# A change to a kernel

A Trainium2 kernel in raw Bass. Each change is traced through the code before it is run; then its result is given, and at the end why.

## The inputs

From the reference program:

~~~python
D_MODEL = 1024
BATCH = 1
SEQ = 256
DEPTH = 2
MLA_HEADS = 16
MLA_Q_RANK = 384
MLA_KV_RANK = 256
MLA_NOPE = 64
MLA_ROPE = 32
MLA_QK = MLA_NOPE + MLA_ROPE
MLA_V = 64
ROPE_THETA = 10000.0
Q_BLOCK = 128
GLA_HEADS = 4
GLA_DK = D_MODEL // 2 // GLA_HEADS
GLA_DV = D_MODEL // GLA_HEADS
GLA_GATE_RANK = 16
GLA_TAU = 16.0
GLA_CHUNK = 64
PEER_HEADS = 8
PEER_NKEYS = 128
PEER_EXPERTS = PEER_NKEYS * PEER_NKEYS
PEER_QDIM = 128
PEER_HALF = PEER_QDIM // 2
PEER_TOPK = 16
PEER_BLOCK = 128
NORM_EPS = 1e-6
N_MLA = (DEPTH + 1) // 2
N_GLA = DEPTH // 2
DEPTH_2 = 1
CHUNK = 64
D_CONV = 1024
CONV_WIDTH = 3
HEAD_DIM = 64
N_HEADS = 16
D_ATT = N_HEADS * HEAD_DIM
N_GROUPS = 4
EXPERTS_PER_GROUP = 8
N_EXPERTS = N_GROUPS * EXPERTS_PER_GROUP
TOP_K = 2
D_EXPERT = 512
MOE_BLOCK = 256
EPS = 1e-6
SPLITS = (D_CONV, D_CONV, D_CONV, D_ATT, D_ATT, D_ATT, N_HEADS, D_MODEL, D_MODEL)
D_IN_PROJ = sum(SPLITS)
_drawn_inputs = setup_inputs
def setup_inputs(seed=0):
    out = dict(first_inputs(seed))
    for name, value in second_inputs(seed + 1).items():
        if name != "x":
            out[name + "_2"] = value
    return out
def setup_inputs(seed=0):
    import zlib
    import numpy as np
    out = dict(_drawn_inputs(seed))
    spreads = {}
    factors = {'gla_b_g': 3.02, 'conv_b_2': 4.092, 'norm_final_g_2': 2.881}
    for name, (base, spread) in spreads.items():
        noise = np.random.default_rng([zlib.crc32(name.encode()), seed]).standard_normal(out[name].shape)
        drawn = base * np.exp(spread * noise) if base else spread * noise
        out[name] = __import__('jax').numpy.asarray(drawn.astype(out[name].dtype))
    for name, factor in factors.items():
        out[name] = (out[name] * factor).astype(out[name].dtype)
    return out
~~~

## The kernel

This version passes the check below. Parts that the changes do not touch are left out, as marked.

~~~python
import numpy as np
import concourse.bass as bass
from concourse import mybir
from contextlib import ExitStack
P = 128
S, D = 256, 1024
NT = S // P
KD = D // P
BANK = 512
EPS = 1e-6
NEG = -1e30
QR, KVR, ROPE, NOPE, DV = 384, 256, 32, 64, 64
H, QK = 16, NOPE + ROPE
HALF = ROPE // 2
GH, GDK, GDV, GR, CH = 4, 128, 256, 16, 64
TAU = 16.0
PH, PK, NKEYS = 8, 16, 128
NEXP = NKEYS * NKEYS
FH, FD = 16, 64
# ... lines 20 to 23 left out
NW = 3
# ... lines 25 to 34 left out
def attention_jobs(t):
    jobs = [f"S{t}_0", f"S{t}_1"]
    for g in range(H // 2):
        jobs.append(f"T{t}_{g}")
        if g + 2 < H // 2:
# ... lines 40 to 49 stand in the diff
        return ["x0", "x1", "q", "k", "v0", "v1", "r0", "r1", "low", "gate", "kd", "at", "kv00", "kv01", "kv10",
                "kv11", "o0", "o1", "oT0", "oT1", "out0", "out1"]
    if stage == "mix":
# ... lines 53 to 75 stand in the diff
    if stage == "route":
        return ["exp"]
    if stage == "gla":
        return ["exp", "ln", "eb", "ekd"]
# ... lines 80 to 92 stand in the diff
        for name in lists(*key):
            n += 1
            out[key + (name,)] = n
    return out
JOB = number(stage_jobs)
STEP = {kind: number(lambda s, v, kind=kind: stage_steps(kind, s, v)) for kind in ("dve", "act")}
# ... lines 99 to 114 left out
        for key in beside:
# ... lines 116 to 121 left out
class Rows:
# ... lines 123 to 130 left out
    def upto(self, job):
        self.until(ROW_TARGET[job - 1])
    def part(self, job, i, n):
        at = ROW_TARGET[job - 2]
# ... lines 135 to 138 left out
    def two(w, names, c0=0):
# ... lines 140 to 161 left out
def build(nc, a, out):
    f32, i32, u32 = mybir.dt.float32, mybir.dt.int32, mybir.dt.uint32
    ALU, ACT, AX = mybir.AluOpType, mybir.ActivationFunctionType, mybir.AxisListType
    X = AX.X
    ctx = ExitStack()
    with ctx:
        def sb(name, shape, dt=f32):
            return ctx.enter_context(nc.sbuf_tensor(name, shape, dt))
        def sem(name):
# ... lines 171 to 179 stand in the diff
        iota64 = sb("iota64", [P, SLOTS])
        inv_freq = sb("inv_freq", [P, HALF])
        pos_i = sb("pos_i", [P, NT], i32)
        lat_gain = sb("lat_gain", [P, QR + KVR])
        qn_gain = sb("qn_gain", [P, QK])
        kn_gain = sb("kn_gain", [P, QK])
        on_gain = sb("on_gain", [P, GDV])
        b_gate = sb("b_gate", [P, GH])
        w_g2 = sb("w_g2", [GR, GH * GDK])
# ... lines 189 to 192 left out
        small = sb("small", [P, 256])
# ... lines 194 to 197 left out
        kept = sb("kept", [P, 6144])
        work = sb("work", [P, 8960])
# ... lines 200 to 206 left out
        psum = ctx.enter_context(nc.psum_tensor("psum", [P, 8, BANK], f32))
        def carve(region, at, *shape):
            n = int(np.prod(shape))
            v = region[:, at:at + n]
            if len(shape) == 2:
                v = v.rearrange("p (a b) -> p a b", a=shape[0])
            if len(shape) == 3:
                v = v.rearrange("p (a b c) -> p a b c", a=shape[0], b=shape[1])
            return v
        xn = carve(work, 0, D)
        xT = carve(work, 1024, KD, P)
        m_lat, m_cT = carve(work, 2048, QR + KVR + ROPE), carve(work, 2720, 5, P)
        m_q, m_k = carve(work, 3360, H, QK), carve(work, 4896, H, QK)
        m_qT = carve(work, 6432, H, P)
# ... lines 221 to 227 stand in the diff
        k_V = carve(kept, 4096, NT, D)
        r_S = carve(work, 2048, 2 * PH, NKEYS)
        r_t = carve(work, 2048, PH, PK * PK)
        r_c = carve(work, 4096, PH, PK * PK)
# ... lines 232 to 249 left out
        g_mid = carve(kept, 0, GH, GDV)
        g_state = carve(kept, 1024, GH, GDV)
        x_xT = carve(work, 0, KD, S)
        x_z = carve(work, 2048, KD, S + 2)
        x_q, x_k = carve(work, 4112, KD, S), carve(work, 6160, KD, S)
        x_v = carve(rows, 8192, NT, D)
        x_oT = carve(rows, 10240, KD, S)
        x_cum, x_f = diag[:, 2:4, :].rearrange("p a b -> p (a b)"), carve(kept, 3072, S)
        x_cc, x_cb = carve(rows, 0, KD, S), carve(rows, 2048, KD, S)
# ... lines 259 to 264 stand in the diff
        e_xT = carve(work, 2048, KD, P)
        e_X = carve(work, 3072, 2, D)
        e_P = carve(work, 5120, NT, P)
        e_Pw = carve(work, 5376, NT, P)
        e_PwT = carve(work, 5632, NT, P)
        e_silu = carve(rows, 15360, F)
        e_act = carve(work, 6144, F)
        e_actT = carve(kept, 0, F // P, 2 * SLOTS)
        e_y = carve(work, 6656, D)
# ... lines 274 to 286 left out
        const_ready = sem("const_ready")
        loaded = sem("loaded")
        weights = [sem(f"weights{i}") for i in range(NW)]
        filled = sem("filled")
        emptied = sem("emptied")
        dve_step = sem("dve_step")
        act_step = sem("act_step")
# ... lines 294 to 313 left out
        e_y_read = sem("e_y_read")
        e_done = sem("e_done")
        fin_ready = sem("fin_ready")
        stored = sem("stored")
# ... lines 318 to 325 stand in the diff
            if what[:-1].endswith("_gain"):
                return a[what.split("_")[0] + "_norm_g"][int(what[-1]):int(what[-1]) + 1, :].to_broadcast([P, D])
            if what == "mix_gain":
                return a["norm_mix_g_2"].to_broadcast([P, D])
            if what == "moe_gain":
                return a["norm_ffn_g_2"].to_broadcast([P, D])
# ... lines 332 to 344 left out
        def e_slot(s):
            if s < NW:
                base = ring[:, s, :]
            else:
                base = rows[:, (s - NW) * KD * BANK:(s - NW + 1) * KD * BANK]
# ... lines 350 to 353 left out
        def _(sp):
# ... lines 355 to 369 left out
            for n, (key, (what, c0, cols, last)) in enumerate(PIECES):
                if n >= NW:
                    old_key, old = PIECES[n - NW]
                    sp.wait_ge(emptied, JOB[old_key + (old[3],)])
                sp.dma_start(piece_view(n), piece_source(what, c0, cols)).then_inc(weights[n % NW], 16)
            sp.wait_ge(emptied, JOB[("moe", 0, "r1")])
            sp.dma_start(fin_gain, a["norm_final_g_2"].to_broadcast([P, D])).then_inc(fin_ready, 16)
# ... lines 377 to 390 left out
            sp.wait_ge(dve_step, STEP["dve"][("moe", 0, "keys")])
            most = sp.value_load(e_cnt_i[0:1, 0:1], min_val=0, max_val=S)
# ... lines 393 to 395 left out
                        load_pair(r, i, r * PAIRS + i)
            sp.wait_ge(fin_ready, 17)
            sp.dma_start(out.rearrange("(t p) d -> p t d", p=P), e_out).then_inc(stored, 16)
            sp.wait_ge(stored, 16)
# ... lines 400 to 406 stand in the diff
            for j in range(HALF):
# ... lines 408 to 418 stand in the diff
            second = rows[:, 0:CH]
            pool.affine_select(out=chunk_causal[:], in_=chunk_causal[:], compare_op=ALU.is_ge, fill=0.0, base=0,
                               pattern=[[1, CH]], channel_multiplier=-1)
            pool.affine_select(out=second, in_=ones[:, 0:CH], compare_op=ALU.is_ge, fill=0.0, base=CH,
                               pattern=[[1, CH]], channel_multiplier=-1).then_inc(const_ready, 1)
            pool.wait_ge(const_ready, 2)
            pool.affine_select(out=second, in_=second, compare_op=ALU.is_ge, fill=0.0, base=-CH,
                               pattern=[[0, CH]], channel_multiplier=1).then_inc(const_ready, 1)
            pool.wait_ge(const_ready, 3)
            pool.tensor_tensor(chunk_causal[:], chunk_causal[:], second, ALU.add).then_inc(const_ready, 1)
            def fetch_u(n):
                g, r = n // P, n % P
                if r == 0:
                    pool.wait_ge(dve_step, STEP["dve"][("route", g, "ready")])
# ... lines 433 to 450 left out
        def _(dve):
            links = [0]
            def link(ins):
                links[0] += 1
                ins.then_inc(dve_link, 1)
                dve.wait_ge(dve_link, links[0])
            def V(name, key):
                dve.sem_inc(dve_step, 1)
                done_names.append(key + (name,))
# ... lines 460 to 462 left out
            def got(key, name):
                last_got[0] = JOB[key + (name,)]
                rows_done.upto(last_got[0] - 1)
                dve.wait_ge(emptied, last_got[0])
            def act_got(key, name, job):
                rows_done.upto(JOB[key + (job,)])
                dve.wait_ge(act_step, STEP["act"][key + (name,)])
            def part(i, n):
                rows_done.part(last_got[0], i, n)
            def rstd(col, n, count):
                s = small[:, col:col + n]
                link(V_.tensor_scalar(s, s, 1.0 / count, EPS, ALU.mult, ALU.add))
                y, half = small[:, 80:80 + n], small[:, 100:100 + n]
# ... lines 476 to 482 left out
            def norm(src, dst, gain):
                link(V_.tensor_tensor_reduce(out=dst, in0=src, in1=src, scale=1.0, scalar=0.0, op0=ALU.mult,
                                             op1=ALU.add, accum_out=small[:, 0:1]))
                rstd(0, 1, D)
                link(V_.scalar_tensor_tensor(dst, src, small[:, 0:1], gain, ALU.mult, ALU.mult))
            piece = [0]
            def gain_piece():
                n = next(i for i in range(piece[0], len(PIECES)) if "gain" in PIECES[i][1][0])
# ... lines 491 to 519 stand in the diff
                V("xn", key)
                tr, pf = m_trig, small[:, 16:17]
                ang, kk = tr[:, 0, :], tr[:, 1, :]
                link(V_.tensor_copy(pf, pos_i[:, t:t + 1]))
                link(V_.tensor_scalar(ang, inv_freq[:], pf, None, ALU.mult))
                link(V_.tensor_scalar(kk, ang, float(1 / (2 * np.pi)), 0.0, ALU.mult, ALU.add))
# ... lines 526 to 540 left out
                for c, (o, n) in enumerate(((0, QR), (QR, KVR))):
                    link(V_.tensor_tensor_reduce(out=m_q.rearrange("p h d -> p (h d)")[:, 0:n], in0=m_lat[:, o:o + n], in1=m_lat[:, o:o + n],
                                                 scale=1.0, scalar=0.0, op0=ALU.mult, op1=ALU.add,
                                                 accum_out=small[:, 2 + c:3 + c]))
# ... lines 545 to 554 left out
                for i, (x, g) in enumerate(((m_q, qn_gain), (m_k, kn_gain))):
# ... lines 556 to 564 left out
                    link(V_.tensor_tensor(x, x, g[:].unsqueeze(1).to_broadcast([P, H, QK]), ALU.mult))
                    x1, x2 = x[:, :, NOPE:NOPE + HALF], x[:, :, NOPE + HALF:QK]
# ... lines 567 to 569 left out
                    V_.tensor_tensor(t3, x2, cos, ALU.mult)
                    link(V_.tensor_tensor(t4, x1, sin, ALU.mult))
                    V_.tensor_tensor(x1, t1, t2, ALU.subtract)
                    link(V_.tensor_tensor(x2, t3, t4, ALU.add))
# ... lines 574 to 580 stand in the diff
            def top16(vals, idxs, src):
                link(V_.max(vals[:, 0:8], src))
                link(V_.max_index(idxs[:, 0:8], vals[:, 0:8], src))
                link(V_.match_replace(src, vals[:, 0:8], src, -3e38))
                link(V_.max(vals[:, 8:16], src))
                link(V_.max_index(idxs[:, 8:16], vals[:, 8:16], src))
            def route(v):
# ... lines 588 to 632 left out
                den = small[:, 40:40 + PH]
# ... lines 634 to 637 left out
            def row(n):
                if n >= P + LAG and (n - LAG) % P == 0:
                    add_experts((n - LAG) // P - 1)
                if n < NU:
# ... lines 642 to 644 left out
                    V_.tensor_tensor_reduce(out=u, in0=u, in1=px[:, g % 2, :], scale=1.0, scalar=0.0, op0=ALU.mult,
                                            op1=ALU.add, accum_out=hid[:, r:r + 1]).then_inc(u_used, 1)
# ... lines 647 to 652 left out
            rows_done = Rows(row)
# ... lines 654 to 661 left out
            def gla(t):
# ... lines 663 to 671 left out
                dve.wait_ge(act_step, STEP["act"][key + ("ln",)])
# ... lines 673 to 681 left out
                dve.wait_ge(act_step, STEP["act"][key + ("eb",)])
# ... lines 683 to 686 left out
                dve.wait_ge(act_step, STEP["act"][key + ("ekd",)])
# ... lines 688 to 701 left out
                o3 = g_o.rearrange("p (h v) -> p h v", h=GH)
# ... lines 703 to 723 left out
            def mix(v):
# ... lines 725 to 734 left out
                for c in range(KD):
                    link(V_.tensor_scalar(x_cc[:, c, :], x_z[:, c, 0:S], conv_w[:, 0, c:c + 1], conv_b[:, c:c + 1], ALU.mult, ALU.add))
                    for i in (1, 2):
                        link(V_.scalar_tensor_tensor(x_cc[:, c, :], x_z[:, c, i:i + S], conv_w[:, i, c:c + 1], x_cc[:, c, :],
                                                     ALU.mult, ALU.add))
                got(key, "f")
                link(V_.scalar_tensor_tensor(x_nf_(), x_f[0:FH], -1.0, x_f[0:FH], ALU.mult, ALU.max))
                V("abs", key)
                act_got(key, "ln", "f")
                link(V_.scalar_tensor_tensor(x_f[0:FH], x_f[0:FH], 0.0, x_nf_(), ALU.min, ALU.subtract))
                link(V_.tensor_tensor_scan(x_cum[0:FH, 0:P], ones[0:FH, :], x_f[0:FH, 0:P], 0.0, ALU.mult, ALU.add))
                link(V_.tensor_tensor_scan(x_cum[0:FH, P:S], ones[0:FH, :], x_f[0:FH, P:S], x_cum[0:FH, P - 1:P],
# ... lines 747 to 754 stand in the diff
                V_.tensor_tensor(x_yc, x_yc, x_gc, ALU.mult)
                link(V_.tensor_tensor(x_ya, x_ya, x_ga, ALU.mult))
                link(V_.tensor_tensor(x_yc, x_yc, x_ya, ALU.add))
                V("m", key)
                got(key, "o11")
                link(V_.tensor_tensor(h[:, :, :], h[:, :, :], x_v, ALU.add))
                V("resid", key)
            def x_nf_():
                return x_xn[0:FH, 0:S]
            def moe(v):
# ... lines 765 to 773 left out
                mx, den, gv = small[:, 60:62], small[:, 62:64], small[:, 64:66]
# ... lines 775 to 832 left out
                def pair(r, i, n):
# ... lines 834 to 845 left out
                    V_.tensor_tensor(e_act, e_silu, psum[:, 7, :], ALU.mult).then_inc(e_act_ready, 1)
# ... lines 847 to 859 left out
            dve.wait_ge(const_ready, 4)
# ... lines 861 to 873 left out
        def _(act):
            A_ = nc.scalar
            done_jobs, done_steps, links = [], [], [0]
            def empty(key, name, *moves):
                act.wait_ge(filled, JOB[key + (name,)])
                for dst, src, func, scale, bias in moves:
                    last = A_.activation(dst, src, func, scale=scale, bias=bias) if bias is not None else \
                        A_.activation(dst, src, func, scale=scale)
                last.then_inc(emptied, 1)
                done_jobs.append(key + (name,))
                if name != "gate":
                    rows_done.upto(JOB[key + (name,)])
            def copy(key, name, dst, cols=None, scale=1.0, func=ACT.Copy, parts=P):
                src = job_bank(key, name)
                if cols is not None:
                    src = src[:, 0:cols]
                src = src[0:parts]
                n = len(dst.shape)
                if n == 3:
                    src = src.rearrange("p (a b) -> p a b", a=dst.shape[1])
                empty(key, name, (dst, src, func, scale, None))
            def seen(key, name):
                act.wait_ge(dve_step, STEP["dve"][key + (name,)])
            def A(name, key, last):
                last.then_inc(act_step, 1)
                done_steps.append(key + (name,))
            def link(ins):
# ... lines 901 to 928 stand in the diff
                    copy(key, f"x{i}", xT[:, 4 * i:4 * i + 4, :])
                seen(key, "cos_arg")
                A("trig", key, A_.activation(m_trig[:, 2:4, :], m_trig[:, 0:2, :], ACT.Sin))
                copy(key, "down0", m_lat[:, 0:BANK])
                copy(key, "down1", m_lat[:, BANK:], QR + KVR + ROPE - BANK)
                copy(key, "cq", m_cT[:, 0:3, :], 3 * P)
                copy(key, "ckv", m_cT[:, 3:5, :], 2 * P)
                for i in range(3):
                    copy(key, f"q{i}", m_q.rearrange("p h d -> p (h d)")[:, i * BANK:(i + 1) * BANK])
                for i in range(4):
                    src = job_bank(key, f"kv{i}").rearrange("p (h d) -> p h d", h=4)
                    vdst = k_V[:, t, i * 4 * DV:(i + 1) * 4 * DV].rearrange("p (h d) -> p h d", h=4)
                    empty(key, f"kv{i}", (m_k[:, 4 * i:4 * i + 4, 0:NOPE], src[:, :, 0:NOPE], ACT.Copy, 1.0, None),
                          (vdst, src[:, :, NOPE:], ACT.Copy, 1.0, None))
                for i in range(4):
# ... lines 944 to 950 stand in the diff
                key = ("route", v)
                for i in range(2):
                    copy(key, f"x{i}", xT[:, 4 * i:4 * i + 4, :])
                for i in range(2):
                    copy(key, f"q{i}", r_qT[:, 4 * i:4 * i + 4, :])
                for i in range(4):
                    halves = r_S.rearrange("p (h c) n -> p h c n", c=2)
                    copy(key, f"s{i}", halves[:, 4 * (i // 2):4 * (i // 2) + 4, i % 2, :])
                seen(key, "shift")
                A("exp", key, A_.activation(gate[:, v % 2, :], gate[:, v % 2, :], ACT.Exp))
            def row(n):
                if n >= BLK and n % BLK == 0 and n <= NU:
# ... lines 963 to 965 left out
                    A_.activation(gel[:, c], hid[:, c], ACT.Gelu).then_inc(gelu_ready, 1)
                n -= LAG
                if n >= 0:
# ... lines 969 to 972 left out
                    A_.activation(diag[:, n % DIAGS, :], ident[:], ACT.Copy, scale=wgt[:, n % P:n % P + 1]).then_inc(diag_ready, 1)
            rows_done = Rows(row)
            def gla(t):
# ... lines 976 to 990 left out
                act.wait_ge(act_step, STEP["act"][key + ("exp",)])
# ... lines 992 to 997 left out
                for hh in range(GH):
                    for c in range(2):
                        cs = slice(c * CH, (c + 1) * CH)
                        last = A_.activation(g_kd[:, hh, cs], g_b[:, hh, cs], ACT.Exp, scale=-1.0,
                                             bias=g_b[:, hh, (c + 1) * CH - 1:(c + 1) * CH])
# ... lines 1003 to 1015 left out
            def mix(v):
# ... lines 1017 to 1023 left out
                for i in range(2):
                    for t in range(NT):
                        copy(key, f"v{i}{t}", x_v[:, t, i * BANK:(i + 1) * BANK])
                empty(key, "f", (x_f[0:FH], job_bank(key, "f")[0:FH, 0:S], ACT.Identity, 1.0, b_forget[:, :]))
                seen(key, "abs")
                nf = x_xn[0:FH, 0:S]
                A("exp", key, A_.activation(nf, nf, ACT.Exp, scale=-1.0))
                act.wait_ge(act_step, STEP["act"][key + ("exp",)])
                A("ln", key, A_.activation(nf, nf, ACT.Ln, bias=1.0))
                for m, dst in (("gc", x_gc), ("ga", x_ga)):
# ... lines 1034 to 1040 stand in the diff
                        copy(key, f"{m}{i}", dst[:, 2 * i:2 * i + 2, :])
                for i in range(2):
                    for t in range(NT):
                        copy(key, f"o{i}{t}", x_v[:, t, i * BANK:(i + 1) * BANK])
            def moe(v):
                key = ("moe", 0)
                for t in range(NT):
                    if t:
                        act.wait_ge(filled, JOB[key + ("x10",)])
                    for i in range(2):
                        copy(key, f"x{t}{i}", e_X[:, t, :].rearrange("p (k n) -> p k n", k=KD)[:, 4 * i:4 * i + 4, :])
                for t in range(NT):
                    copy(key, f"r{t}", e_lg[:, t, :], NG + NE)
                seen(key, "gshift")
                g4, e8 = e_pg[:, :, 0:NG], e_pe
                A("gexp", key, A_.activation(g4, g4, ACT.Exp))
# ... lines 1057 to 1063 stand in the diff
                        A_.activation(e_xT[:, 4 * q:4 * q + 4, :], psum[:, 4 + q, :].rearrange("p (a b) -> p a b", a=4),
                                      ACT.Copy).then_inc(e_X_read, 1)
                    act.wait_ge(e_gu_filled, 2 * n + 1)
                    A_.activation(e_silu, psum[:, 6, :], ACT.Silu).then_inc(e_silu_ready, 1)
                    act.wait_ge(e_turned, 2 * n + 3)
                    A_.activation(e_PwT, psum[:, 4, 0:NT * P].rearrange("p (a b) -> p a b", a=NT), ACT.Copy).then_inc(e_turned_read, 1)
                    act.wait_ge(e_turned, 2 * n + 4)
                    A_.activation(e_actT, psum[:, 6, :].rearrange("p (a b) -> p a b", a=F // P), ACT.Copy).then_inc(e_turned_read, 1)
                    for c in range(2):
                        act.wait_ge(e_y_filled, 2 * n + c + 1)
                        A_.activation(e_y[:, c * BANK:(c + 1) * BANK], psum[:, 4 + c, :], ACT.Copy).then_inc(e_y_read, 1)
                act.wait_ge(dve_step, STEP["dve"][key + ("keys",)])
# ... lines 1076 to 1083 left out
            act.wait_ge(const_ready, 4)
# ... lines 1085 to 1096 left out
        def _(pe):
            mm, tp = nc.tensor.matmul, nc.tensor.transpose
            done_jobs, piece = [], [0]
            def seen(key, name):
                pe.wait_ge(dve_step, STEP["dve"][key + (name,)])
            def got(key, name):
                pe.wait_ge(emptied, JOB[key + (name,)])
            def open_bank(key, name):
                n = JOB[key + (name,)]
                if n > NB:
                    pe.wait_ge(emptied, n - NB)
                return job_bank(key, name)
            def close(key, name, last):
                last.then_inc(filled, 1)
# ... lines 1111 to 1119 left out
            def transposes(key, name, sources):
                bank, at = open_bank(key, name), 0
                for s in sources:
                    parts, n = s.shape[1], s.shape[0]
                    last = tp(bank[0:parts, at:at + n], s, ident[0:n, 0:n])
                    at += n
                close(key, name, last)
            def chunks(x, i):
                return [x[:, c * P:(c + 1) * P] for c in range(4 * i, 4 * i + 4)]
            def project(key, name, lhs, rhs, kn, cols):
                bank = open_bank(key, name)
                for k in range(kn):
                    last = mm(bank[:, 0:cols], lhs(k), rhs(k), start=k == 0, stop=k == kn - 1)
                close(key, name, last)
            def project_T(key, name, w, cols, x, n):
                bank = open_bank(key, name)
                for i, c0 in enumerate(cols):
                    for k in range(KD):
# ... lines 1138 to 1153 stand in the diff
                    got(key, f"T{t}_{g}")
                    bank = open_bank(key, f"O{t}_{g}")
# ... lines 1156 to 1165 stand in the diff
                for i in range(2):
                    transposes(key, f"x{i}", chunks(xn, i))
                got(key, "x1")
                for i, cols in enumerate((BANK, QR + KVR + ROPE - BANK)):
                    w = next_piece()
                    project(key, f"down{i}", lambda k: xT[:, k, :], lambda k: w[:, k, :], KD, cols)
                seen(key, "lat")
# ... lines 1173 to 1175 left out
                for i in range(3):
                    w = next_piece()
                    project(key, f"q{i}", lambda k: m_cT[:, k, :], lambda k: w[:, k, :], QR // P, BANK)
                got(key, "ckv")
                for i in range(4):
                    w = next_piece()
                    project(key, f"kv{i}", lambda k: m_cT[:, 3 + k, :], lambda k: w[:, k, :], KVR // P, BANK)
                seen(key, "qk")
                for i in range(4):
                    transposes(key, f"qT{i}", [m_q[:, hh, :] for hh in range(4 * i, 4 * i + 4)])
# ... lines 1186 to 1195 stand in the diff
            def route(v):
                key, b = ("route", v), v % 2
                seen(key, "xn")
                for i in range(2):
                    transposes(key, f"x{i}", chunks(px[:, b, :], i))
                got(key, "x1")
# ... lines 1202 to 1204 left out
                for i in range(4):
                    bank = open_bank(key, f"s{i}")
                    for j in range(4):
                        hh, c = 4 * (i // 2) + j, i % 2
                        half = slice(c * 64, (c + 1) * 64)
# ... lines 1210 to 1224 left out
            rows_done = Rows(row)
            def gla(t):
# ... lines 1227 to 1236 left out
                w, bank = next_piece(), open_bank(key, "low")
# ... lines 1238 to 1241 left out
                bank = open_bank(key, "gate")
# ... lines 1243 to 1247 left out
                bank = open_bank(key, "at")
# ... lines 1249 to 1254 left out
                for c in range(2):
                    cs = slice(c * CH, (c + 1) * CH)
                    for i in range(2):
                        bank = open_bank(key, f"kv{c}{i}")
                        for e in range(2):
                            hh = 2 * i + e
# ... lines 1261 to 1264 left out
                for i in range(2):
                    bank = open_bank(key, f"o{i}")
                    for e in range(2):
                        hh = 2 * i + e
# ... lines 1269 to 1281 left out
            def mix(v):
# ... lines 1283 to 1295 left out
                for i in range(2):
                    w = next_piece()
                    for t in range(NT):
                        project(key, f"v{i}{t}", lambda k: x_xT[:, k, t * P:(t + 1) * P], lambda k: w[:, k, :], KD, BANK)
                w, bank = next_piece(), open_bank(key, "f")
                for k in range(KD):
                    last = mm(bank[0:FH, 0:S], w[:, k, :], x_xT[:, k, :], start=k == 0, stop=k == KD - 1)
                close(key, "f", last)
                for m in ("gc", "ga"):
                    pair_T(m, x_xT)
# ... lines 1306 to 1322 stand in the diff
                    w = next_piece()
                    for t in range(NT):
                        project(key, f"o{i}{t}", lambda k: x_yc[:, k, t * P:(t + 1) * P], lambda k: w[:, k, :], KD, BANK)
            def moe(v):
                key = ("moe", 0)
                for t in range(NT):
                    seen(key, f"xn{t}")
# ... lines 1330 to 1336 left out
                seen(key, "picked")
                bank = open_bank(key, "rank")
                mm(bank[:, 0:NE], before[:], e_A[:, 0, :], start=True, stop=True)
                mm(bank[:, NE:2 * NE], ones[:], e_A[:, 0, :], start=True, stop=False)
                mm(bank[:, NE:2 * NE], before[:], e_A[:, 1, :], start=False, stop=True)
                mm(bank[:, 2 * NE:3 * NE], ones[:], e_A[:, 0, :], start=True, stop=False)
# ... lines 1343 to 1349 stand in the diff
                        for c in range(4):
                            for t in range(NT):
                                ch = 4 * q + c
                                last = mm(psum[:, 4 + q, c * P:(c + 1) * P], hn[:, t, ch * P:(ch + 1) * P], e_P[:, t, :],
# ... lines 1354 to 1381 left out
                    for c in range(2):
                        pe.wait_ge(e_y_read, 2 * n + c + 1)
                        for t in range(NT):
                            mm(psum[:, 2 * t + c, :], e_PwT[:, t, :], e_y[:, c * BANK:(c + 1) * BANK],
                               start=False, stop=False, skip_group_check=True)
# ... lines 1387 to 1389 left out
                    pair(0, i, i)
                most = pe.value_load(e_cnt_i[0:1, 0:1], min_val=0, max_val=S)
                for r in range(1, ROUNDS):
                    with pe.If(most > r * SLOTS):
# ... lines 1394 to 1400 stand in the diff
            run = {"mla": mla, "route": route, "gla": gla, "mix": mix, "moe": moe}
            for stage, v in BEFORE:
                run[stage](v)
            for g, beside in enumerate(BESIDE):
                for stage, v in beside:
                    run[stage](v)
                rows_done.close(g)
# ... lines 1408 to 1447 left out
~~~

## The check

Each version is built for the chip and then run in the instruction-level simulator with its race detector on. The run must end, and the outputs must be finite and agree with the reference within bounds. A version can fail by a data race, a semaphore race, a deadlock, NaN or inf, wrong values, a read of memory that it has not written, or a refusal by the build. The simulator fills memory that was never written with NaN and refuses most reads of bytes that still belong to an earlier tile.

## Change 1, to the kernel above

~~~diff
--- before.py
+++ after.py
@@ -40,10 +40,12 @@
             jobs.append(f"S{t}_{g + 2}")
         jobs.append(f"O{t}_{g}")
     return jobs
+def turned_jobs(t):
+    return [f"oT{t}_0", f"oT{t}_1"]
 def stage_jobs(stage, v):
     if stage == "mla":
         return (["x0", "x1", "down0", "down1", "cq", "ckv", "q0", "q1", "q2", "kv0", "kv1", "kv2", "kv3"]
-                + [f"qT{i}" for i in range(4)] + [f"kT{i}" for i in range(4)] + attention_jobs(v) + ["out0", "out1"])
+                + [f"qT{i}" for i in range(4)] + [f"kT{i}" for i in range(4)] + attention_jobs(v) + turned_jobs(v) + ["out0", "out1"])
     if stage == "route":
         return ["x0", "x1", "q0", "q1"] + [f"s{i}" for i in range(4)]
     if stage == "gla":
@@ -53,23 +55,22 @@
         return (["x00", "x01", "x10", "x11"]
                 + [f"{m}{i}" for m in ("cc", "cu", "cb", "q", "k") for i in range(4)]
                 + ["v00", "v01", "v10", "v11", "f"] + [f"{m}{i}" for m in ("gc", "ga") for i in range(4)]
-                + attention_jobs(0) + attention_jobs(1)
+                + attention_jobs(0) + attention_jobs(1) + turned_jobs(0) + turned_jobs(1)
                 + [f"yc{i}" for i in range(4)] + [f"ya{i}" for i in range(4)] + ["o00", "o01", "o10", "o11"])
     return ["x00", "x01", "x10", "x11", "r0", "r1", "rank"]
-def attention_steps(t, kind):
-    names = {"dve": ("m", "p"), "act": ("e",)}[kind]
-    return [f"{n}{t}_{g}" for g in range(H // 2) for n in names]
+def attention_order(t):
+    return [f"m{t}_{g}" for g in range(H // 2)]
 def stage_steps(kind, stage, v):
     if kind == "dve":
         if stage == "mla":
-            return (["xn", "cos_arg", "lat", "qk"] + attention_order(v) + ["resid"])
+            return ["xn", "cos_arg", "lat", "qk"] + attention_order(v) + [f"n{v}", "resid"]
         if stage == "route":
             return ["xn", "shift", "ready"]
         if stage == "gla":
             return ["xn", "abs", "b", "qd", "kd", "at", "state1", "on", "state2", "resid"]
         if stage == "mix":
             return (["xn0", "xn1", "abs", "cum"] + attention_order(0) + attention_order(1)
-                    + ["convy", "m", "resid"])
+                    + ["n0", "n1", "convy", "m", "resid"])
         return ["xn0", "xn1", "gshift", "eshift", "picked", "keys"]
     if stage == "mla":
         return ["trig"] + [f"e{v}_{g}" for g in range(H // 2)]
@@ -80,13 +81,6 @@
     if stage == "mix":
         return ["exp", "ln"] + [f"e{t}_{g}" for t in range(2) for g in range(H // 2)]
     return ["gexp", "eexp"]
-def attention_order(t):
-    out = [f"m{t}_0"]
-    for g in range(H // 2):
-        if g + 1 < H // 2:
-            out.append(f"m{t}_{g + 1}")
-        out.append(f"p{t}_{g}")
-    return out
 def number(lists):
     out, n = {}, 0
     for key in STAGES:
@@ -171,9 +165,9 @@
             return ctx.enter_context(nc.semaphore(name))
         h = sb("h", [P, NT, D])
         ident = sb("ident", [P, P])
-        causal = sb("causal", [P, P])
+        mask = sb("mask", [P, 2 * P])
+        zeros, causal = mask[:, 0:P], mask[:, P:2 * P]
         ones = sb("ones", [P, P])
-        zeros = sb("zeros", [P, P])
         before = sb("before", [P, P])
         chunk_causal = sb("chunk_causal", [P, CH])
         iota16 = sb("iota16", [P, PK])
@@ -221,7 +215,7 @@
         m_sq = carve(work, 6432, H, QK)
         m_S = carve(work, 3360, 2, BANK)
         m_pT = carve(work, 4384, 2, BANK)
-        m_oT = carve(work, 5408, H // 2, P)
+        m_o, m_oT = carve(work, 0, D), carve(work, 5408, H // 2, P)
         m_rope = carve(work, 1024, 4, H, HALF)
         m_trig = carve(work, 8480, 4, HALF)
         k_T = carve(kept, 0, H, S)
@@ -259,6 +253,7 @@
         x_gc, x_ga = carve(rows, 4096, KD, S), carve(rows, 6144, KD, S)
         x_S, x_pT = (px[:, i, :].rearrange("p (a b) -> p a b", a=2) for i in range(2))
         x_ncum = diag[:, 0:2, :].rearrange("p a b -> p (a b)")
+        x_o = [carve(kept, 3328 + t * D, D) for t in range(NT)]
         x_xn = carve(kept, 2048, D)
         x_yc, x_ya = x_cc, carve(kept, 0, KD, S)
         hn = carve(work, 0, NT, D)
@@ -318,8 +313,6 @@
         block = ctx.enter_context(nc.Block())
         NCONST = 8
         SMALL_LOADS = 14
-        def heads_of(g):
-            return [4 * (g // 2) + g % 2, 4 * (g // 2) + g % 2 + 2]
         def job_bank(key, name):
             return psum[:, (JOB[key + (name,)] - 1) % NB, :]
         def piece_source(what, c0, n):
@@ -400,7 +393,7 @@
         @block.gpsimd
         def _(pool):
             pool.memset(ident[:], 0.0)
-            pool.memset(causal[:], 0.0)
+            pool.memset(causal, 0.0)
             pool.memset(ones[:], 1.0)
             pool.memset(before[:], 1.0)
             pool.memset(chunk_causal[:], 1.0)
@@ -408,11 +401,11 @@
                 pool.memset(inv_freq[:, j:j + 1], float(np.float32(10000.0) ** np.float32(-j / HALF)))
             pool.iota(iota16[:], [[1, PK]], base=0, channel_multiplier=0, allow_small_or_imprecise_dtypes=True)
             pool.iota(iota64[:], [[1, SLOTS]], base=0, channel_multiplier=0, allow_small_or_imprecise_dtypes=True)
-            pool.memset(zeros[:], 0.0).then_inc(const_ready, 1)
+            pool.memset(zeros, 0.0).then_inc(const_ready, 1)
             pool.wait_ge(const_ready, 1)
             pool.affine_select(out=ident[:], in_=ident[:], compare_op=ALU.not_equal, fill=1.0, base=0,
                                pattern=[[-1, P]], channel_multiplier=1)
-            pool.affine_select(out=causal[:], in_=causal[:], compare_op=ALU.is_ge, fill=NEG, base=0,
+            pool.affine_select(out=causal, in_=causal, compare_op=ALU.is_ge, fill=-NEG, base=0,
                                pattern=[[-1, P]], channel_multiplier=1)
             pool.affine_select(out=before[:], in_=before[:], compare_op=ALU.is_gt, fill=0.0, base=0,
                                pattern=[[1, P]], channel_multiplier=-1)
@@ -491,29 +484,27 @@
                 piece[0] = n + 1
                 dve.wait_ge(weights[n % NW], 16 * (n // NW + 1))
                 return piece_view(n)
-            def attend(key, t, Sb):
+            def attend(key, t, Sb, scale):
                 w = (t + 1) * P
-                def first(g):
+                for g in range(H // 2):
                     s = Sb[:, g % 2, 0:2 * w].rearrange("p (a w) -> p a w", a=2)
-                    mx = small[:, 8 + 4 * (g % 2):10 + 4 * (g % 2)]
-                    got(key, f"S{t}_{g}")
-                    link(V_.tensor_tensor(s[:, :, t * P:w], s[:, :, t * P:w], causal[:].unsqueeze(1).to_broadcast([P, 2, P]), ALU.add))
-                    link(V_.tensor_reduce(mx, s, X, ALU.max))
-                    link(V_.tensor_tensor(s, s, mx.unsqueeze(2).to_broadcast([P, 2, w]), ALU.subtract))
+                    low = small[:, 8 + 2 * (g % 2):10 + 2 * (g % 2)]
+                    rows_done.upto(JOB[key + (f"S{t}_{g}",)] - 1)
+                    if g >= 2:
+                        dve.wait_ge(filled, JOB[key + (f"T{t}_{g - 2}",)])
+                    dve.wait_ge(filled, JOB[key + (f"S{t}_{g}",)])
+                    bank = job_bank(key, f"S{t}_{g}")[:, 0:2 * w].rearrange("p (a w) -> p a w", a=2)
+                    link(V_.scalar_tensor_tensor(s, bank, -scale, mask[:, 2 * P - w:].unsqueeze(1).to_broadcast([P, 2, w]),
+                                                 ALU.mult, ALU.add))
+                    link(V_.tensor_reduce(low, s, X, ALU.min))
                     V(f"m{t}_{g}", key)
-                def second(g):
-                    s = Sb[:, g % 2, 0:2 * w].rearrange("p (a w) -> p a w", a=2)
-                    den = small[:, 10 + 4 * (g % 2):12 + 4 * (g % 2)]
-                    act_got(key, f"e{t}_{g}", f"O{t}_{g - 2}" if g >= 2 else f"S{t}_1")
-                    link(V_.tensor_reduce(den, s, X, ALU.add))
-                    link(V_.reciprocal(den, den))
-                    link(V_.tensor_tensor(s, s, den.unsqueeze(2).to_broadcast([P, 2, w]), ALU.mult))
-                    V(f"p{t}_{g}", key)
-                first(0)
-                for g in range(H // 2):
-                    if g + 1 < H // 2:
-                        first(g + 1)
-                    second(g)
+            def divide(key, t, o):
+                got(key, f"O{t}_7")
+                den = small[:, 128 + H * t:128 + H * (t + 1)]
+                o3 = o.rearrange("p (h d) -> p h d", h=H)
+                link(V_.reciprocal(den, den))
+                link(V_.tensor_tensor(o3, o3, den.unsqueeze(2).to_broadcast([P, H, DV]), ALU.mult))
+                V(f"n{t}", key)
             def mla(t):
                 key = ("mla", t)
                 norm(h[:, t, :], xn, gain_piece())
@@ -574,7 +565,8 @@
                     if i == 0:
                         part(5, 10)
                 V("qk", key)
-                attend(key, t, m_S)
+                attend(key, t, m_S, float(QK) ** -0.5)
+                divide(key, t, m_o)
                 got(key, "out1")
                 link(V_.tensor_tensor(h[:, t, :], h[:, t, :], xn, ALU.add))
                 V("resid", key)
@@ -747,8 +739,10 @@
                                            ALU.mult, ALU.add))
                 link(V_.tensor_scalar(x_ncum[0:FH], x_cum[0:FH], -1.0, None, ALU.mult))
                 V("cum", key)
-                attend(key, 0, x_S)
-                attend(key, 1, x_S)
+                attend(key, 0, x_S, 1.0)
+                attend(key, 1, x_S, 1.0)
+                for t in range(NT):
+                    divide(key, t, x_o[t])
                 link(V_.tensor_tensor(x_cb, x_cb, x_cc, ALU.mult))
                 V("convy", key)
                 got(key, "ya3")
@@ -901,28 +895,30 @@
                 links[0] += 1
                 ins.then_inc(act_link, 1)
                 act.wait_ge(act_link, links[0])
-            def attend(key, t, Sb, pT, oT, scale):
+            def attend(key, t, Sb, pT, o):
                 w = (t + 1) * P
-                def scores(g):
-                    if g >= 2:
-                        act.wait_ge(filled, JOB[key + (f"T{t}_{g - 2}",)])
-                    copy(key, f"S{t}_{g}", Sb[:, g % 2, 0:2 * w], 2 * w, scale)
                 def exps(g):
                     seen(key, f"m{t}_{g}")
-                    A(f"e{t}_{g}", key, A_.activation(Sb[:, g % 2, 0:2 * w], Sb[:, g % 2, 0:2 * w], ACT.Exp))
-                scores(0)
-                scores(1)
+                    for e in range(2):
+                        s = Sb[:, g % 2, e * w:(e + 1) * w]
+                        den = 128 + H * t + 2 * g + e
+                        low = 8 + 2 * (g % 2) + e
+                        last = A_.activation(s, s, ACT.Exp, scale=-1.0, bias=small[:, low:low + 1], accum_out=small[:, den:den + 1])
+                        if e == 0:
+                            last.then_inc(emptied, 1)
+                            done_jobs.append(key + (f"S{t}_{g}",))
+                    A(f"e{t}_{g}", key, last)
+                    rows_done.upto(JOB[key + (f"S{t}_{g}",)])
                 exps(0)
+                exps(1)
                 for g in range(H // 2):
-                    if g + 1 < H // 2:
-                        exps(g + 1)
                     copy(key, f"T{t}_{g}", pT[:, g % 2, 0:2 * w], 2 * w)
                     if g + 2 < H // 2:
-                        scores(g + 2)
-                    half = slice((g % 2) * DV, (g % 2 + 1) * DV)
-                    empty(key, f"O{t}_{g}", (oT[half, 2 * (g // 2):2 * (g // 2) + 2, :],
-                                             job_bank(key, f"O{t}_{g}")[half, 0:2 * P].rearrange("p (a b) -> p a b", a=2),
-                                             ACT.Copy, 1.0, None))
+                        exps(g + 2)
+                    copy(key, f"O{t}_{g}", o[:, g * P:(g + 1) * P], P)
+            def turn(key, t, oT):
+                for i in range(2):
+                    copy(key, f"oT{t}_{i}", oT[:, 4 * i:4 * i + 4, :])
             def mla(t):
                 key = ("mla", t)
                 for i in range(2):
@@ -944,7 +940,8 @@
                     copy(key, f"qT{i}", m_qT[0:QK, 4 * i:4 * i + 4, :], parts=QK)
                 for i in range(4):
                     copy(key, f"kT{i}", k_T[0:QK, 4 * i:4 * i + 4, t * P:(t + 1) * P], parts=QK)
-                attend(key, t, m_S, m_pT, m_oT, float(QK) ** -0.5)
+                attend(key, t, m_S, m_pT, m_o)
+                turn(key, t, m_oT)
                 for i in range(2):
                     copy(key, f"out{i}", xn[:, i * BANK:(i + 1) * BANK])
             def route(v):
@@ -1034,7 +1031,9 @@
                     for i in range(4):
                         copy(key, f"{m}{i}", dst[:, 2 * i:2 * i + 2, :], func=ACT.Sigmoid)
                 for t in range(NT):
-                    attend(key, t, x_S, x_pT, x_oT[:, :, t * P:(t + 1) * P], 1.0)
+                    attend(key, t, x_S, x_pT, x_o[t])
+                for t in range(NT):
+                    turn(key, t, x_oT[:, :, t * P:(t + 1) * P])
                 seen(key, "convy")
                 for m, dst in (("yc", x_yc), ("ya", x_ya)):
                     for i in range(4):
@@ -1057,7 +1056,7 @@
                 seen(key, "eshift")
                 A("eexp", key, A_.activation(e8, e8, ACT.Exp))
                 copy(key, "rank", e_rank, 3 * NE)
-                link(A_.activation(e_PwT, zeros[:].unsqueeze(1).to_broadcast([P, NT, P]), ACT.Copy))
+                link(A_.activation(e_PwT, zeros.unsqueeze(1).to_broadcast([P, NT, P]), ACT.Copy))
                 def pair(r, i, n):
                     for q in range(2):
                         act.wait_ge(e_X_filled, 2 * n + q + 1)
@@ -1138,16 +1137,15 @@
                         last = mm(bank[:, i * n:(i + 1) * n], w[:, k, c0:c0 + P], x[:, k, :], start=k == 0, stop=k == KD - 1)
                 close(key, name, last)
             def attend(key, t, score, Sb, pT, vals):
+                w = (t + 1) * P
                 def scores(g):
                     bank = open_bank(key, f"S{t}_{g}")
-                    w = (t + 1) * P
-                    for e in range(2):
-                        last = score(heads_of(g)[e], bank[:, e * w:(e + 1) * w], w)
+                    last = score(g, [bank[:, e * w:(e + 1) * w] for e in range(2)], w)
                     close(key, f"S{t}_{g}", last)
                 scores(0)
                 scores(1)
                 for g in range(H // 2):
-                    seen(key, f"p{t}_{g}")
+                    pe.wait_ge(act_step, STEP["act"][key + (f"e{t}_{g}",)])
                     transposes(key, f"T{t}_{g}", [Sb[:, g % 2, c * P:(c + 1) * P] for c in range(2 * (t + 1))])
                     if g + 2 < H // 2:
                         scores(g + 2)
@@ -1156,10 +1154,13 @@
                     for e in range(2):
                         for kt in range(t + 1):
                             c = e * (t + 1) + kt
-                            half = slice((g % 2) * DV, (g % 2 + 1) * DV)
-                            last = mm(bank[half, e * P:(e + 1) * P], vals(kt, heads_of(g)[e]), pT[:, g % 2, c * P:(c + 1) * P],
+                            last = mm(bank[:, e * DV:(e + 1) * DV], pT[:, g % 2, c * P:(c + 1) * P], vals(kt, 2 * g + e),
                                       start=kt == 0, stop=kt == t)
                     close(key, f"O{t}_{g}", last)
+            def turn(key, t, o):
+                seen(key, f"n{t}")
+                for i in range(2):
+                    transposes(key, f"oT{t}_{i}", chunks(o, i))
             def mla(t):
                 key = ("mla", t)
                 seen(key, "xn")
@@ -1186,10 +1187,13 @@
                 for i in range(4):
                     transposes(key, f"kT{i}", [m_k[:, hh, :] for hh in range(4 * i, 4 * i + 4)])
                 got(key, "kT3")
-                def score(hh, bank, w):
-                    return mm(bank, m_qT[0:QK, hh, :], k_T[0:QK, hh, 0:w], start=True, stop=True)
+                def score(g, banks, w):
+                    for e in range(2):
+                        last = mm(banks[e], m_qT[0:QK, 2 * g + e, :], k_T[0:QK, 2 * g + e, 0:w], start=True, stop=True)
+                    return last
                 attend(key, t, score, m_S, m_pT, lambda kt, hh: k_V[:, kt, hh * DV:(hh + 1) * DV])
-                got(key, f"O{t}_7")
+                turn(key, t, m_o)
+                got(key, f"oT{t}_1")
                 for i in range(2):
                     w = next_piece()
                     project(key, f"out{i}", lambda k: m_oT[:, k, :], lambda k: w[:, k, :], KD, BANK)
@@ -1306,17 +1310,20 @@
                 seen(key, "cum")
                 got(key, "v11")
                 for t in range(NT):
-                    def score(hh, bank, w):
-                        g, half = hh // 2, slice(hh % 2 * FD, (hh % 2 + 1) * FD)
-                        qs = slice(t * P, (t + 1) * P)
-                        pick = ident[0:FH, hh:hh + 1]
-                        mm(bank, x_q[half, g, qs], x_k[half, g, 0:w], start=True, stop=False)
-                        mm(bank, x_cum[0:FH, qs], pick.to_broadcast([FH, w]), start=False, stop=False)
-                        return mm(bank, pick.to_broadcast([FH, P]), x_ncum[0:FH, 0:w], start=False, stop=True)
+                    def score(g, banks, w):
+                        for e in range(2):
+                            half = slice(e * FD, (e + 1) * FD)
+                            mm(banks[e], x_q[half, g, t * P:(t + 1) * P], x_k[half, g, 0:w], start=True, stop=False)
+                        for e in range(2):
+                            pick = ident[0:FH, 2 * g + e:2 * g + e + 1].to_broadcast([FH, P])
+                            last = mm(banks[e], pick, x_ncum[0:FH, 0:w], start=False, stop=True)
+                        return last
                     attend(key, t, score, x_S, x_pT, lambda kt, hh: x_v[:, kt, hh * FD:(hh + 1) * FD])
+                for t in range(NT):
+                    turn(key, t, x_o[t])
                 seen(key, "convy")
                 pair_T("yc", x_cb)
-                got(key, "O1_7")
+                got(key, "oT1_1")
                 pair_T("ya", x_oT)
                 seen(key, "m")
                 for i in range(2):
@@ -1343,7 +1350,7 @@
                 close(key, "rank", mm(bank[:, 2 * NE:3 * NE], ones[:], e_A[:, 1, :], start=False, stop=True))
                 got(key, "rank")
                 for b in range(4):
-                    mm(psum[:, b, :], zeros[:], hn[:, 0, 0:BANK], start=True, stop=False, skip_group_check=True)
+                    mm(psum[:, b, :], zeros, hn[:, 0, 0:BANK], start=True, stop=False, skip_group_check=True)
                 def pair(r, i, n):
                     pe.wait_ge(e_P_ready, n + 1)
                     for q in range(2):
@@ -1394,7 +1401,7 @@
                         with pe.Fori(0, PAIRS) as i:
                             pair(r, i, r * PAIRS + i)
                 for b in range(4):
-                    last = mm(psum[:, b, :], zeros[:], hn[:, 0, 0:BANK], start=False, stop=True, skip_group_check=True)
+                    last = mm(psum[:, b, :], zeros, hn[:, 0, 0:BANK], start=False, stop=True, skip_group_check=True)
                 last.then_inc(e_done, 1)
             pe.wait_ge(loaded, 16 * SMALL_LOADS)
             pe.wait_ge(const_ready, 4)
~~~

### Trace

1. The hunks, in order.
- `turned_jobs` adds jobs oT{t}_0 and oT{t}_1 after the attention jobs of mla and mix. `attention_order` shrinks to m steps, and n{t} steps appear.
- `mask` [P, 256] replaces `causal` and `zeros`, which become its halves. The causal fill becomes +1e30.
- `m_o` is work 0..1024, `x_o[t]` is kept 3328 + 1024t, and `heads_of` goes.
- DVE `attend` reads the score bank from PSUM into Sb, takes a min into `small`, and signals m. `divide` scales o by 1/den.
- ACT `attend` runs two Exp with bias and `accum_out`, increments `emptied` for S, and copies T and O. `turn` copies oT.
- PE: T waits on act_step, O is matmul(pT, vals), `turn` transposes o, and `score(g, banks, w)` does both heads. The mix score loses its cum row term and loops over e twice.
- moe reads `zeros` without `[:]`.

2. Mask arithmetic. `bank * -scale + mask[:, 2 * P - w:]`: at t=0, w=128 takes columns 128..256, the causal half. At t=1 it takes all 256, zeros for keys 0..127 and then causal. The affine select keeps 0 where p - j >= 0 and fills 1e30 elsewhere. The min over negated scores is -max. ACT computes exp(-s + low), which is exp(score - max), and masked entries give exp(-1e30) = 0. The signs agree. Both halves are memset before `const_ready` 1, and the consumers shown wait for 4.

3. Job order against the `emptied` count. The list is S0 S1 T0 S2 O0 T1 S3 O1 and so on to T7 O7. ACT does exps(0), exps(1), then T0, exps(2), O0, T1, exps(3), O1; at g=6 and g=7 no exps follow. The increments come in list order. The S increment sits on the e=0 Exp, which follows `seen(m)`, and m follows the DVE's linked read of that bank. PE therefore cannot reopen the bank before it is read.

4. Is Sb slot reuse ordered? DVE writes slot 0 for g=2 after `filled` for T0. PE issued T0 after waiting act_step e0, which is on the second Exp. Thus both Exps and the transposes have read slot 0. The `low` columns 8..11 alternate by g%2 under the same wait. At t=1, S1_0 is filled after T0_7 and O0_7 on PE, whose matmuls complete in order. The slots are free by then.

5. Is there a cycle? T_g needs e_g, e_g needs m_g, and m_g needs filled S_g and T_{g-2}. PE issues S_{g+2} right after T_g, and ACT copies T_g before exps(g+2). O_g needs T_g emptied. At g=0, 3 and 7 each wait points to earlier work. `divide` waits for O_7, `turn` waits for n, and ACT copies oT after that. In mix both divides follow m1_7, and PE's turns follow both attends, so the order matches on three engines. The cycle question closes.

6. Den columns are 128 + 16t + 2g + e, at most 159, inside 256. DVE reads them after emptied O{t}_7; that O7 follows PE's wait on e7, so all sixteen are written. `rstd` scratch at 80 and 100 with n=16 ends at 116. Other users of 128..159 would lie in omitted lines.

7. Buffers. `m_o` overlays xn. The xn transposes finished before `x1` was emptied, and the `out` copies into xn come after the oT transposes, through filled. `x_o` covers kept 3328..5376, and x_f ends at 3328, so the printed mix views do not overlap it; carves at omitted lines cannot be checked. O now writes all 128 partitions, columns e*64 of one bank, each e closed before the next starts. Column g*128 + e*64 is head 2g+e, which matches `chunks(o, i)` feeding the out projection.

8. Operand legality. The DVE `scalar_tensor_tensor` has one PSUM input and one SBUF input, as the Trainium skill's PSUM page allows. The Exp bias is [P,1], and the accumulator output is an ACTIVATE feature.

9. The MLA score: each e does one matmul with start=True, stop=True. The second start clears bits of a finished group, whose data stays. Nothing accumulates afterwards, so this is fine.

10. The mix score. First loop:
`mm(banks[e], x_q[half, g, t * P:(t + 1) * P], x_k[half, g, 0:w], start=True, stop=False)` for e=0, then e=1. Second loop: `last = mm(banks[e], pick, x_ncum[0:FH, 0:w], start=False, stop=True)`.
The banks are `bank[:, e * w:(e + 1) * w]`. At t=0 these are columns 0..128 and 128..256, and at t=1 columns 0..256 and 256..512. Both lie in the same 2 KiB bank, on all 128 partitions.
Is the group for e=0 still open when e=1 starts? Yes: its stop=True matmul comes third. The PSUM page of the Trainium skill states that a first matmul clears the written bits of the entire bank on every quadrant it touches, not only its own columns.
Hand run at t=0, g=0. Matmul 1 writes q.k of head 0 and sets bits 0..127. Matmul 2 clears all 512 column bits, writes q.k of head 1 and sets 128..255. Matmul 3, start=False on columns 0..127, finds clear bits and overwrites with -cum_k. Matmul 4 on columns 128..255 finds set bits and adds. Head 0 loses its q.k, and head 1 is right.
The same holds at g=3 and g=7 and for t=1. Every even head is wrong: eight of sixteen. The parent code closed each head's group before the next start.

11. Does dropping the `x_cum` row term matter too? It adds one value per query row over all keys, which softmax removes. It is harmless. `pick.to_broadcast([FH, P])` against `x_ncum` gives -cum[k] for head 2g+e in every row, which is correct.

12. Does the loss of q.k reach the output? The even heads attend by forget decay alone, finite and normalised, so no NaN arises. x_o, then x_oT, the `ya` projection, the gate, and the residual h carry it into moe and the output. Nothing cancels it.

13. A second look at matmuls 1 and 2: K=64 at partitions 0..63 and then 64..127 are different row tiles writing one bank with no wait between them. The PSUM page warns that different row tiles may not access one bank at once, which is a possible collision. The old code also went from a K=16 tile at row 0 to a head at rows 64..127 in one bank, but that does not prove the pattern safe. This remains possible, not certain.

14. Could a group check stop the run? Some moe matmuls pass `skip_group_check=True`, and these do not, so some check exists; its rule is not visible.

15. Weighing. The lost partial sum of the even heads in mix happens on every schedule and is silent by the written-bit rule. The row-tile overlap and a refusal over the open groups rank below it. The synchronisation of the new softmax path holds on the printed lines. The forecast is finite outputs that miss the reference, with a refusal as the lesser chance.

Verdict before the run: it gives wrong values (chance of passing: 4 in 100).

### Result

The version failed with a data race.

~~~text
PsumBankConflict: PSUM bank conflict (core 0): PE WRITE(psum) and the earlier PE WRITE(psum) both use PSUM bank 1, partitions 0-31, and nothing orders them: the earlier instruction is PE instruction #2565 and engine PE is only synchronized with PE instructions through #2484. PSUM collision: two Tensor Engine matmuls from different row tiles (stationary operands at SBUF partitions 0 and 64, tiling mode 64x128) write the same PSUM bank quadrant (partitions 0-127 and 0-127) without ordering. The PE array runs different row tiles of one tiling mode concurrently; on trn2 this is NRT error 1004 (PSUM_COLLISION) at 4 or more fp32 columns per matmul and silently wrong sums at 1-2 columns.
Prior Instruction I-15171 :  PE Matmult wait:S[emptied]>=206 out=[dt.float32@psum_set+512:[[4096, 128], [1, 128]]] in=[dt.float32@work_set+6160:[[8960, 64], [1, 128]], dt.float32@work_set+4112:[[8960, 64], [1, 128]]] start_tensor_calc=True stop_tensor_calc=False tile_size=(64, 128) tile_position=(0, 0) 
Current Instruction I-15172 :  PE Matmult out=[dt.float32@psum_set+640:[[4096, 128], [1, 128]]] in=[dt.float32@work_set+579600:[[8960, 64], [1, 128]], dt.float32@work_set+577552:[[8960, 64], [1, 128]]] start_tensor_calc=True stop_tensor_calc=False tile_size=(64, 128) tile_position=(64, 0) 
~~~

## Trying a fix

Step 13 found it: both score matmuls write bank 1, from stationary partitions 0 and 64 in mode 64x128, unordered. Pairing equal-parity heads keeps one row tile per bank; finishing each head before the next also cures step 10's bit clearing. Head-indexed sums and output columns must follow.

~~~diff
--- before.py
+++ after.py
@@ -314,4 +314,6 @@
         NCONST = 8
         SMALL_LOADS = 14
+        def heads_of(g):
+            return [4 * (g // 2) + g % 2, 4 * (g // 2) + g % 2 + 2]
         def job_bank(key, name):
             return psum[:, (JOB[key + (name,)] - 1) % NB, :]
@@ -902,5 +904,5 @@
                     for e in range(2):
                         s = Sb[:, g % 2, e * w:(e + 1) * w]
-                        den = 128 + H * t + 2 * g + e
+                        den = 128 + H * t + heads_of(g)[e]
                         low = 8 + 2 * (g % 2) + e
                         last = A_.activation(s, s, ACT.Exp, scale=-1.0, bias=small[:, low:low + 1], accum_out=small[:, den:den + 1])
@@ -916,5 +918,6 @@
                     if g + 2 < H // 2:
                         exps(g + 2)
-                    copy(key, f"O{t}_{g}", o[:, g * P:(g + 1) * P], P)
+                    heads = o.rearrange("p (a c d) -> p a c d", a=H // 2, c=2)
+                    copy(key, f"O{t}_{g}", heads[:, 2 * (g // 2):2 * (g // 2) + 2, g % 2, :], P)
             def turn(key, t, oT):
                 for i in range(2):
@@ -1155,5 +1158,5 @@
                         for kt in range(t + 1):
                             c = e * (t + 1) + kt
-                            last = mm(bank[:, e * DV:(e + 1) * DV], pT[:, g % 2, c * P:(c + 1) * P], vals(kt, 2 * g + e),
+                            last = mm(bank[:, e * DV:(e + 1) * DV], pT[:, g % 2, c * P:(c + 1) * P], vals(kt, heads_of(g)[e]),
                                       start=kt == 0, stop=kt == t)
                     close(key, f"O{t}_{g}", last)
@@ -1189,6 +1192,6 @@
                 got(key, "kT3")
                 def score(g, banks, w):
-                    for e in range(2):
-                        last = mm(banks[e], m_qT[0:QK, 2 * g + e, :], k_T[0:QK, 2 * g + e, 0:w], start=True, stop=True)
+                    for e, hh in enumerate(heads_of(g)):
+                        last = mm(banks[e], m_qT[0:QK, hh, :], k_T[0:QK, hh, 0:w], start=True, stop=True)
                     return last
                 attend(key, t, score, m_S, m_pT, lambda kt, hh: k_V[:, kt, hh * DV:(hh + 1) * DV])
@@ -1312,9 +1315,8 @@
                 for t in range(NT):
                     def score(g, banks, w):
-                        for e in range(2):
-                            half = slice(e * FD, (e + 1) * FD)
-                            mm(banks[e], x_q[half, g, t * P:(t + 1) * P], x_k[half, g, 0:w], start=True, stop=False)
-                        for e in range(2):
-                            pick = ident[0:FH, 2 * g + e:2 * g + e + 1].to_broadcast([FH, P])
+                        for e, hh in enumerate(heads_of(g)):
+                            half = slice(hh % 2 * FD, (hh % 2 + 1) * FD)
+                            mm(banks[e], x_q[half, hh // 2, t * P:(t + 1) * P], x_k[half, hh // 2, 0:w], start=True, stop=False)
+                            pick = ident[0:FH, hh:hh + 1].to_broadcast([FH, P])
                             last = mm(banks[e], pick, x_ncum[0:FH, 0:w], start=False, stop=True)
                         return last
~~~

Each bank now takes its 64-row matmuls from one row tile, with the 16-row decay matmul after each, an order the passing parent also used. Each group closes before the next clears bits. The denominator column, value head and output column all use the same head, so `divide` and `turn` see natural order. The remaining risk is the four-dimensional view of `o`, or a reuse of `kept` or `small` in omitted lines that the race hid. Chance of passing: 77 in 100.

The patched version passed the check.

The run passed, so the check meets neither a bank conflict nor wrong values; the patched version was not run on a chip. The patch cures the fault without an added wait. It gives up adjacent heads per bank, the removal of `heads_of` and the contiguous copy of O, in MLA as well. The one-tile pairing and the closing of each group went in together, so neither is proven alone.

## Why change 1 failed

The rule that decides is on the PSUM page of the Trainium skill: different row tiles of one tiling mode may not write one PSUM bank quadrant at the same time, and software has to order them. Queue order does not serve. A chip is harmed: the page measured error 1004 at 4 or more columns, and each of these matmuls writes at least 128.

What protected these lines before the change was `heads_of`: heads of equal parity kept every q.k matmul of a bank on one row tile.

The trace in hindsight. Step 13 found the very pair, "K=64 at partitions 0..63 and then 64..127 are different row tiles writing one bank with no wait between them", and then set it aside as "possible, not certain". It stopped at the parent's K=16 tile beside a head at rows 64..127. That is another shape: the rule as the message words it concerns row tiles of one tiling mode, and both q.k matmuls here have K=64.

Step 1 noted that "`heads_of` goes", and no step asked why it existed.

Step 15 therefore ranked wrongly: the conflict arises at matmul 2, before matmul 3 can lose anything. Step 10's lost partial sum is sound by the PSUM page but was not seen in a run; the patched version lacks it. Step 14's fear of a refusal did not come about.

To carry over. When a change alters which heads share a PSUM bank, list each matmul's stationary start partition and tiling mode: two of one tiling mode at different row tiles in one bank quadrant, with no wait or explicit drain between them, collide although they share the queue.
